# A change to a kernel

A Trainium2 kernel in Tile for eight cores. Each change is traced through the code before it is run; then its result is given, and at the end why.

## The inputs

From the reference program:

~~~python
D_MODEL = 1024
BATCH = 1
SEQ = 1024
DEPTH = 2
N_MIXERS = 2
N_CONV_LAYERS = (DEPTH + 1) // 2
N_ATTN_LAYERS = DEPTH // 2
WIDTH = D_MODEL
N_PROJ = 4
CONV_K = 3
N_DIFF_HEADS = 8
HEAD_DIM = 64
V_DIM = 2 * HEAD_DIM
N_MAPS = 2 * N_DIFF_HEADS
NUM_BUCKETS = 32
MAX_EXACT = NUM_BUCKETS // 2
REL_MAX_DIST = 128
Q_BLOCK = 128
RMS_EPS = 1e-6
kernel_name = "hybrid_shortconv_diffattn_trunk"
_drawn_inputs = setup_float32
def setup_float32(seed: int = 0) -> dict:
    key = jax.random.key(0)
    ks = jax.random.split(key, 13)
    f32 = jnp.float32
    x = jax.random.normal(ks[0], (BATCH, SEQ, D_MODEL), f32)
    norm_g = 1.0 + 0.02 * jax.random.normal(ks[1], (DEPTH, D_MODEL), f32)
    w_in = jax.random.normal(ks[2], (DEPTH, D_MODEL, N_PROJ * WIDTH), f32) * D_MODEL ** -0.5
    w_out = jax.random.normal(ks[3], (DEPTH, WIDTH, D_MODEL), f32) * WIDTH ** -0.5
    conv_w = jax.random.normal(ks[4], (N_CONV_LAYERS, WIDTH, CONV_K), f32) * CONV_K ** -0.5
    lambda_q1 = 0.1 * jax.random.normal(ks[5], (N_ATTN_LAYERS, HEAD_DIM), f32)
    lambda_k1 = 0.1 * jax.random.normal(ks[6], (N_ATTN_LAYERS, HEAD_DIM), f32)
    lambda_q2 = 0.1 * jax.random.normal(ks[7], (N_ATTN_LAYERS, HEAD_DIM), f32)
    lambda_k2 = 0.1 * jax.random.normal(ks[8], (N_ATTN_LAYERS, HEAD_DIM), f32)
    subln_g = 1.0 + 0.02 * jax.random.normal(ks[9], (N_ATTN_LAYERS, V_DIM), f32)
    rel_bias = 0.5 * jax.random.normal(ks[10], (NUM_BUCKETS, N_MAPS), f32)
    final_g = 1.0 + 0.02 * jax.random.normal(ks[11], (D_MODEL,), f32)
    return {"x": x, "norm_g": norm_g, "w_in": w_in, "w_out": w_out, "conv_w": conv_w,
            "lambda_q1": lambda_q1, "lambda_k1": lambda_k1, "lambda_q2": lambda_q2,
            "lambda_k2": lambda_k2, "subln_g": subln_g, "rel_bias": rel_bias,
            "final_g": final_g}
def setup_float32(seed=0):
    import zlib
    import numpy as np
    out = dict(_drawn_inputs(seed))
    spreads = {}
    factors = {'lambda_q1': 64.0,
     'lambda_q2': 3.051,
     'lambda_k2': 4.731,
     'subln_g': 21.768,
     'final_g': 8.003}
    for name, (base, spread) in spreads.items():
        noise = np.random.default_rng([zlib.crc32(name.encode()), seed]).standard_normal(out[name].shape)
        drawn = base * np.exp(spread * noise) if base else spread * noise
        out[name] = __import__('jax').numpy.asarray(drawn.astype(out[name].dtype))
    for name, factor in factors.items():
        out[name] = (out[name] * factor).astype(out[name].dtype)
    return out
def setup_inputs():
    return {k: jnp.asarray(v).astype(jnp.bfloat16) for k, v in setup_float32(0).items()}
~~~

## The kernel

This version passes the check below.

~~~python
import math
import ml_dtypes
import numpy as np
import concourse.bass as bass
from concourse import mybir
A = mybir.AluOpType
AF = mybir.ActivationFunctionType
AX = mybir.AxisListType.X
BF = mybir.dt.bfloat16
F32 = mybir.dt.float32
W8 = ("core_a", "core_b", "hbm")
CHUNKS = ((0, 4), (4, 8))
NT = 8
MIX = (0, 1, 2, 3)
SUBS = ((0, 0, 1), (1, 0, 2), (1, 1, 2))
EPS = 1e-6
LAMBDA_INIT = 0.8 - 0.6 * math.exp(-0.3)
MASK = -1e30
SYNC = mybir.DependencyInfo(mybir.DependencyClass.Sync, mybir.DependencyReason.DATA)
def input_shard_spec():
    return {
        "x": (None, None, W8),
        "conv_w": (None, W8, None),
        "rel_bias": (None, W8),
        "norm_g": (None, W8),
    }
def _bucket(d):
    d = np.asarray(d, np.int64)
    ds = np.maximum(d, 1).astype(np.float32)
    large = 16 + (np.log(ds / np.float32(16)) / np.float32(math.log(8)) * np.float32(16)).astype(np.int32)
    return np.where(d < 16, d, np.minimum(large, 31))
def _onehots():
    oh = np.zeros((33, 2, 384), np.float32)
    for x in range(383):
        for j, d in ((0, 255 - x), (1, x - 127)):
            if d < 0:
                oh[32, j, x] = 1.0
            else:
                oh[int(_bucket(d)), j, x] += 1.0
                oh[31, j, x] -= 1.0
    return oh.reshape(33, 768)
class Plan:
    HOP = 0.13
    def __init__(self, banks, start):
        self.tasks, self.banks, self.start, self.parts = {}, banks, start, {}
    def add(self, name, eng, dur, deps, fn, take=None, free=(), lag=0.0, at=0.0, bonus=0.0):
        assert name not in self.tasks, name
        key = name if isinstance(name, str) else " ".join(map(str, name))
        eng = MOVED.get(key, eng)
        if isinstance(dur, dict):
            dur = dur[eng]
        self.tasks[name] = dict(name=name, key=key, eng=eng, dur=dur, deps=list(deps), fn=fn, take=take, free=tuple(free),
                                lag=lag, at=at, bonus=bonus + BONUS.get(key, 0.0))
        return eng
    def split(self, name, keys):
        self.tasks[name]["take"] = (keys[0], len(keys))
        for k in keys:
            self.parts[k] = 1
    def order(self):
        T = self.tasks
        users, prio, left = {n: [] for n in T}, {}, {}
        for t in T.values():
            for d in t["deps"]:
                users[d].append(t["name"])
            for k in t["free"]:
                left[k] = left.get(k, 0) + 1
        wait = {n: len(t["deps"]) for n, t in T.items()}
        topo = [n for n in T if not wait[n]]
        for n in topo:
            for u in users[n]:
                wait[u] -= 1
                if not wait[u]:
                    topo.append(u)
        assert len(topo) == len(T)
        for n in reversed(topo):
            t = T[n]
            prio[n] = t["dur"] + t["lag"] + t["bonus"] + self.HOP + max([prio[u] for u in users[n]], default=0.0)
        size = {t["take"][0]: t["take"][1] for t in T.values() if t["take"]}
        size.update(self.parts)
        ready = {e: [] for e in self.start}
        wait = {n: len(t["deps"]) for n, t in T.items()}
        when = {n: t["at"] for n, t in T.items()}
        for n, t in T.items():
            if not wait[n]:
                ready[t["eng"]].append((when[n], -prio[n], t["key"], n))
        free_at, out, back = dict(self.start), [], []
        banks, now, todo = self.banks, 0.0, len(T)
        while todo:
            nxt = []
            for b in [b for b in back if b[0] <= now + 1e-9]:
                banks += b[1]
                back.remove(b)
            for eng, rl in ready.items():
                if free_at[eng] > now + 1e-9:
                    nxt.append(free_at[eng])
                    continue
                best = None
                for r in rl:
                    if r[0] > now + 1e-9:
                        nxt.append(r[0])
                    elif (best is None or r[1:3] < best[1:3]) and not (T[r[3]]["take"] and banks < T[r[3]]["take"][1]):
                        best = r
                if best is None:
                    continue
                rl.remove(best)
                n = best[3]
                t = T[n]
                todo -= 1
                out.append((now, n))
                end = now + t["dur"]
                free_at[eng] = end
                nxt.append(end)
                if t["take"]:
                    banks -= t["take"][1]
                for k in t["free"]:
                    left[k] -= 1
                    if not left[k]:
                        back.append((end + self.HOP, size[k]))
                for u in users[n]:
                    when[u] = max(when[u], end + t["lag"] + self.HOP)
                    wait[u] -= 1
                    if not wait[u]:
                        ready[T[u]["eng"]].append((when[u], -prio[u], T[u]["key"], u))
            nxt += [b[0] for b in back]
            nxt = [x for x in nxt if x > now + 1e-9]
            assert nxt or not todo
            now = min(nxt, default=now)
        return out
    def emit(self, fill):
        busy = self.start["PE"]
        for s, n in self.order():
            t = self.tasks[n]
            if t["eng"] == "PE":
                if s - busy > 0.5:
                    fill[0] += int((s - busy) * 0.7 / 0.2625)
                busy = s + t["dur"]
            t["fn"]()
        fill[0] = 0
BONUS = {
    "a2a0 0": -0.8, "a2a0 1": -1.5, "a2a1 0": 486.0, "a2a1 1": 150.7, "a2a1 2": -10.5, "a2d1 0": 6.8, "a2d1 1": -80.1,
    "a2d1 2": 13.8, "ad 0": 214.4, "ad 1": -3.2, "ad 3": -2.6, "ag1 0 0": 0.3, "ag1 0 1": 11.2, "ag1 1 0": 65.3, "ag1 1 1": 49.8,
    "agd 0 0": 9.9, "agd 0 1": 113.3, "agd 1 0": 22.2, "agd 2 0": 9.1, "agd1 0 0": -0.3, "agd1 0 1": 18.4, "agd1 1 0": -29.3,
    "agd1 1 1": -33.5, "agf 0 0": -3.6, "agf 0 1": 223.0, "agf 1 0": 110.4, "agf 2 0": -17.5, "av 0": 109.5, "av 1": -4.9,
    "av 3": -31.4, "av 4": 79.5, "av 5": -15.4, "av 6": 15.7, "av 7": -3.2, "b0 0": 33.9, "b0 1": -8.6, "b0' 1": -60.7,
    "c0 0": -3.9, "c0 1": -11.3, "c0' 0": -5.4, "c0' 1": -14.5, "c1 0": 4.0, "c1 1": 5.4, "cdiag": -7.4, "cf 0": 241.7,
    "cf 1": 0.6, "cf 3": -19.6, "cf 4": -107.0, "cf 5": 14.8, "cf 6": -9.1, "cf 7": -6.1, "cv 1": -12.4, "dg 0": 4.9, "dg 1": 5.5,
    "e 0 0 0": -2.2, "e 1 0 0": -17.3, "e 1 1 0": -5.9, "e 2 0 0": 156.2, "e 2 1 0": 90.9, "e 3 1 0": 4.6, "e 4 0 0": 1.5,
    "e 4 0 1": 103.0, "e 4 1 0": 23.7, "e 4 1 1": -52.4, "e 5 0 1": 19.9, "e 5 1 0": -7.9, "e 5 1 1": 55.5, "e 6 0 0": 18.6,
    "e 6 0 1": -0.3, "e 6 1 1": -15.0, "e 7 0 0": -17.2, "e 7 0 1": -18.8, "e 7 1 0": -5.2, "e 7 1 1": -17.8, "ev 0 0": -35.9,
    "ev 1 0": -12.1, "ev 3 0": -4.8, "ev 4 0": 2.1, "ev 4 4": 15.0, "ev 5 0": -8.4, "ev 5 4": -17.2, "ev 6 0": -26.7,
    "ev 7 0": -30.3, "ev 7 4": -16.9, "fo 0": 18.5, "fo 1": -168.7, "fo 2": -16.3, "hk": -3.6, "k 0": -0.5, "k 1": 7.5,
    "k' 0": 4.0, "k' 1": 8.5, "ke 0": -1.0, "le": -8.5, "ls": -2.4, "m0 0": -10.0, "m0 1": 5.7, "ms 0": 7.2, "ms 1": 7.2,
    "ms0 0": -31.6, "ms0 1": -17.2, "ms1 0": -88.8, "ms1 1": -114.2, "ms1 2": 22.6, "mx 0 0 0": 18.0, "mx 0 1 0": 5.5,
    "mx 1 0 0": 1.4, "mx 1 1 0": 19.0, "mx 2 0 0": -14.2, "mx 2 1 0": -9.1, "mx 3 0 0": 5.4, "mx 3 1 0": 16.2, "mx 4 0 0": 1.1,
    "mx 4 0 1": -24.5, "mx 4 1 0": -31.6, "mx 4 1 1": 118.1, "mx 5 0 0": 7.8, "mx 5 0 1": 0.6, "mx 5 1 0": 158.6, "mx 5 1 1": 3.1,
    "mx 6 0 0": -5.7, "mx 6 0 1": -10.0, "mx 6 1 0": 38.7, "mx 6 1 1": 8.8, "mx 7 0 0": 13.0, "mx 7 1 0": -23.6, "mx 7 1 1": 11.4,
    "na 0": 387.7, "na 1": -1.3, "na 2": 0.8, "na 3": 0.3, "na 4": 23.4, "na 5": -4.0, "na 6": -47.0, "na 7": -10.5,
    "nlam": -12.7, "nm 0": 24.6, "nm 2": -22.1, "nm 3": 127.1, "nm 4": -14.6, "nm 5": 21.3, "nm 6": 430.7, "nm 7": -0.2,
    "o 0 0": -3.1, "o 0 1": 7.7, "o 1 0": -97.6, "o 1 1": -176.3, "o 1 2": 1.9, "ob 0": -85.5, "ob 1": -25.4, "ob 2": 2.4,
    "ob 3": -3.8, "ob 4": -96.6, "ob 5": -14.9, "ob 6": -40.1, "ob 7": -4.8, "odg 0": 13.3, "odg 1": 19.2, "ot 0": -60.0,
    "ot 1": 104.4, "ot 2": 7.7, "ot 3": -21.3, "ot 4": -53.7, "ot 5": 13.0, "ot 6": -30.6, "ot 7": 5.6, "pa 0 0": 81.2,
    "pa 1 0": 20.1, "pa 3 0": 7.9, "pa 4 0": -4.5, "pa 4 4": 171.3, "pa 5 0": -5.7, "pa 5 4": -13.4, "pa 6 0": -4.6,
    "pa 6 4": 16.5, "pa 7 0": 4.9, "pa 7 4": 0.3, "pb": 14.4, "pf0 0": -2.4, "pf0 1": 16.1, "pf1 0": -151.3, "pf1 1": 25.3,
    "pf1 2": -14.5, "pr 1": 2.6, "pw 0": -1.4, "pw 1": -16.4, "pw 2": -14.3, "pw 3": 202.1, "pw 4": -69.1, "pw 5": -11.9,
    "pw 6": -27.3, "pw 7": -30.7, "pw0 0": 8.4, "pw0 1": 30.2, "pw1 0": 69.6, "pw1 1": -293.2, "pw1 2": -7.0, "q 0": -19.1,
    "q 1": -1.4, "q' 0": -0.3, "q' 1": 9.6, "qe 0": -18.8, "qe 1": -0.2, "r1 0": -12.4, "r1 1": -18.4, "r2 0": -9.1, "r2 1": -1.8,
    "rc 0": 3.3, "rc 1": 7.9, "rr 0": 138.9, "rr 1": 8.2, "rr 2": -6.9, "rr 3": 2.9, "rr 4": 20.2, "rr 5": 7.5, "rr 6": -4.8,
    "rr 7": -6.6, "s 0": 24.8, "s 1": 55.3, "s 3": 11.5, "s 5": 1.2, "s 6": 90.5, "s 7": -20.3, "sa 0": 153.8, "sa 1": -28.5,
    "sa 2": 8.3, "sa 3": 0.6, "sa 4": 68.9, "sa 5": 19.7, "sa 6": 9.7, "sa 7": -12.1, "sgf": 9.9, "sm 0": 33.9, "sm 1": 11.5,
    "sm 3": 15.0, "sm 4": 94.4, "sm 5": -9.5, "sm 6": 1.6, "sm 7": 20.7, "sq 0 0": -20.0, "sq 0 1": -30.3, "sq 1 0": 2.6,
    "sq 1 1": -38.4, "sq 1 2": -14.6, "st 0 0": -16.1, "st 0 1": -8.3, "st 1 0": 23.3, "sz 0": 9.4, "t1 1": -5.6, "th 0": 9.8,
    "ts 0": -12.2, "ts 1": 10.3, "ts 3": 8.1, "ts 4": -13.6, "ts 5": 7.8, "ts 6": 3.5, "ts 7": -3.4, "tz 0": 24.3, "tz 1": -0.3,
    "u0 0": -14.4, "u0 1": 13.2, "u0' 0": 7.1, "v 0": -19.9, "v 1": 5.2, "v' 1": -5.3, "v0 0": 11.4, "v0 1": -15.3, "ve 0": 22.6,
    "ve 1": -22.6, "x1 0": -12.8, "x1 1": -1.0, "xg 0": -0.5, "xg 1": 771.8, "xt 0": -4.2, "xt 1": -8.2, "y0 0": 116.7,
    "y0 1": -2.3, "yt 0": -122.3, "yt 1": 314.1, "yt 2": 297.7, "yt 3": 81.5, "yt 4": 385.9, "yt 5": 8.2, "yt 6": 25.4,
    "z 0": 17.6, "z 1": 31.7, "z' 0": -57.8, "z' 1": 23.3, "z0 0": 8.7, "z0 1": 18.6, "z0' 0": -4.3, "z0' 1": 9.7, "z1 0": 20.1,
    "z1 1": 8.9, "zr 0": 7.1, "zr 1": -37.2,
}
MOVED = {
    "ev 0 0": "DVE", "ev 4 4": "DVE", "ev 6 0": "DVE", "ev 6 4": "ACT", "ke 0": "ACT", "qe 0": "DVE", "qe 1": "DVE",
    "x1 0": "ACT", "x1 1": "ACT",
}
def kernel(tc, ins, outs):
    nc = tc.nc
    out = outs[0]
    G = [list(range(8))]
    PE, DVE, ACT, POOL, SP = nc.tensor, nc.vector, nc.scalar, nc.gpsimd, nc.sync
    C = len(CHUNKS)
    eye = np.eye(128, dtype=np.float32)
    cst = nc.inline_tensor(eye[::-1].astype(ml_dtypes.bfloat16), name="cst")
    ohs = nc.inline_tensor(_onehots().astype(ml_dtypes.bfloat16), name="ohs")
    scr = nc.dram_tensor("bias_scr", [2, 768], BF)
    ET = mybir.EngineType
    with tc.sbuf_pool(name="sb", bufs=1) as sb, tc.sbuf_pool(name="wk", bufs=2) as wk, \
            tc.psum_pool(name="mm", bufs=8) as pmm:
        def mm_tile(name):
            t = pmm.tile([128, 512], F32, name=name, tag="mm")
            if fill[0]:
                n, fill[0] = fill[0], 0
                warm(t[:], n)
            return t
        def warm(dst, n):
            for _ in range(n):
                PE.matmul(dst, lhsT=ones[:, 0:128], rhs=ones[:], start=True, stop=True)
        fill = [0]
        def big_tile(name):
            return mm_tile(name)[:]
        xs = [sb.tile([128, 4, 128], BF, name=f"xs{c}") for c in range(2)]
        def load_xs(c, eng):
            eng.dma_start(out=xs[c][:], in_=ins["x"][0, c * 512:(c + 1) * 512].rearrange("(p t) d -> p t d", p=128))
        idt = sb.tile([128, 128], BF, name="idt")
        flp = sb.tile([128, 128], BF, name="flp")
        cw = sb.tile([128, 3], BF, name="cw")
        ng = sb.tile([128, 2], BF, name="ng")
        load_xs(0, SP)
        ACT.dma_start(out=ng[:], in_=ins["norm_g"].rearrange("l p -> p l"))
        load_xs(1, ACT)
        ACT.dma_start(out=cw[:], in_=ins["conv_w"][0])
        ident, flip = idt[:], flp[:]
        pid = SP.partition_id()
        wi = [sb.tile([128, 4, 8, 128], BF, name=f"wi{l}") for l in range(2)]
        wo = [sb.tile([128, 8, 1024], BF, name=f"wo{l}") for l in range(2)]
        def load_wi(l, g):
            wv = ins["w_in"][l].rearrange("(k p) (g c) -> p g k c", p=128, g=4)
            return SP.dma_start(out=wi[l][:, g], in_=wv[:, g, :, bass.ds(pid * 128, 128)])
        def load_wo(l, j):
            wv = ins["w_out"][l].rearrange("(r p) d -> p r d", p=128)
            return SP.dma_start(out=wo[l][:, 2 * j:2 * j + 2], in_=wv[:, 2 * j:2 * j + 2])
        def after(ins_, dep):
            tc.add_manual_dep(ins_.ins, dep.ins.name, SYNC, reason="pace the load")
            return ins_
        load_wi(0, 3)
        POOL.memset(ident, 0.0)
        POOL.affine_select(out=ident, in_=ident, compare_op=A.not_equal, fill=1.0, base=0, pattern=[[-1, 128]], channel_multiplier=1)
        ones = sb.tile([128, 512], BF, name="ones")
        DVE.memset(ones[:], 1.0)
        mhalf = sb.tile([128, 8], F32, name="mhalf")
        DVE.memset(mhalf[:], -0.5)
        rb = sb.tile([33, 2], BF, name="rb")
        DVE.memset(rb[32:33, :], MASK)
        v0 = sb.tile([128, 2 + NT * 128], BF, name="v0")
        DVE.memset(v0[:, 0:2], 0.0)
        def shared(name, shape, dt=BF):
            return [sb.tile(shape, dt, name=f"{name}{c}") for c in range(2)]
        xall0 = shared("xall0_", [128, 8, 512])
        pall = shared("pall", [128, 8, 5], F32)
        yall0 = shared("yall0_", [128, 8, 64])
        yall1 = [sb.tile([128, 8, 64 // n], BF, name=f"yall1_{s}") for s, (c, b, n) in enumerate(SUBS)]
        xres = shared("xres", [128, 8, 64])
        xall1 = [shared(f"xall1{h}_", [128, 8, 256]) for h in range(2)]
        fall = [shared(f"fall{h}_", [128, 8, 256]) for h in range(2)]
        allbufs = [t[:] for grp in (xall0, pall, xres, yall0, yall1, *xall1, *fall) for t in grp]
        x1b = shared("x1b", [128, 512])
        qT = sb.tile([128, NT * 128], BF, name="qT")
        kT = sb.tile([128, NT * 128], BF, name="kT")
        szT = sb.tile([128, NT * 128], BF, name="szT")
        va = sb.tile([128, NT, 128], BF, name="va")
        y1 = [sb.tile([128, 512 // n], BF, name=f"y1_{s}") for s, (c, b, n) in enumerate(SUBS)]
        hk = sb.tile([128, 2, 256], BF, name="hk")
        nlam = sb.tile([128, 1], F32, name="nlam")
        with tc.collective(replica_groups=G, shared_outs=allbufs, sems=20) as cc, \
                tc.manual_schedule(engines={ET.PE, ET.DVE, ET.Activation, ET.Pool}):
            sems = iter(cc.sems)
            def allgather(dst, src, rows=False):
                s = next(sems)
                pat = "R p f -> S (R p) f" if rows else "R p f -> S p R f"
                inc = cc.remote_dma_broadcast_einops(dst, src, remote_sem=s, repeat=pat)
                cc.wait_inc(s, inc, acquire=[dst])
            def alltoall(dst, src):
                s = next(sems)
                inc = cc.remote_dma_broadcast_einops(dst, src.rearrange("p (s f) -> p s f", s=8), remote_sem=s,
                                                     rearrange="R P S F -> S P R F")
                cc.wait_inc(s, inc, acquire=[dst])
            marks = {}
            def x_stage(c, fill):
                ps = big_tile("xt")
                warm(ps, fill)
                for t in range(4):
                    PE.matmul(ps.rearrange("c (p t) -> c t p", t=4)[:, t], lhsT=xs[c][:, t], rhs=ident, start=True, stop=True)
                if c == 0:
                    DVE.tensor_copy(ngf[:], ng[:])
                w = (256, 512)[c]
                for o in range(0, 512, w):
                    xg = wk.tile([128, 512], BF, name="xg")
                    m = DVE.tensor_scalar(out=xg[:, 0:w], in0=ps[:, o:o + w], scalar1=ngf[:, 0:1], scalar2=None, op0=A.mult)
                    marks.setdefault(("xg", c), m)
                    allgather(xall0[c][:, :, o:o + w], xg[:, 0:w])
                return ps
            def x_square(c):
                sq = wk.tile([128, 4, 128], BF, name="sq")
                ACT.activation(out=sq[:], in_=xs[c][:], func=AF.Square)
                return sq
            def x_sums(c, sq):
                sm = wk.tile([128, 5], F32, name="xsum")
                DVE.tensor_copy(sm[:, 4:5], ngf[:, 1:2])
                marks["row", c] = DVE.reduce_sum(out=sm[:, 0:4], in_=sq[:], axis=AX)
                allgather(pall[c][:], sm[:])
            def x_keep(c, ps):
                xT = wk.tile([128, 512], BF, name="xT")
                ACT.activation(out=by_owner(xT[:], c), in_=by_token(ps[:], c), func=AF.Copy)
                return xT
            def by_token(ap, c):
                return ap if c == 0 else ap.rearrange("p (b s f) -> p b s f", b=2, s=8)
            def by_owner(ap, c):
                return ap if c == 0 else ap.rearrange("p (s b f) -> p b s f", b=2, s=8)
            ngf = sb.tile([128, 2], F32, name="ngf")
            sqA = x_square(0)
            psA = x_stage(0, 4)
            after(load_wi(0, 1), marks["xg", 0])
            x_sums(0, sqA)
            after(load_wi(0, 2), marks["row", 0])
            after(load_wi(0, 0), marks["row", 0])
            sqB = x_square(1)
            psB = x_stage(1, 1)
            x_sums(1, sqB)
            xTA = x_keep(0, psA)
            xTB = x_keep(1, psB)
            zw = big_tile("warm")
            warm(zw, 9)
            alltoall(xres[0][:], xTA[:])
            alltoall(xres[1][:], xTB[:])
            for j in range(4):
                after(load_wo(0, j), marks["row", 1])
            oh = sb.tile([33, 768], BF, name="oh")
            lam4 = sb.tile([128, 4, 64], BF, name="lam4")
            sg = sb.tile([128, 1], BF, name="sg")
            fgp = {n: sb.tile([128, 512 // n], BF, name=f"fgp{n}") for n in (1, 2)}
            after(SP.dma_start(out=oh[:], in_=ohs[:]), marks["row", 1])
            after(SP.dma_start(out=rb[0:32, :], in_=ins["rel_bias"][:, :]), marks["row", 1])
            after(SP.dma_start(out=sg[:], in_=ins["subln_g"].rearrange("o d -> d o")), marks["row", 1])
            for i, n in enumerate(("lambda_q1", "lambda_k1", "lambda_q2", "lambda_k2")):
                after(SP.dma_start(out=lam4[:, i], in_=ins[n][:, :].to_broadcast([128, 64])), marks["row", 1])
            after(SP.dma_start(out=flp[:], in_=cst[:]), marks["row", 1])
            def load_fgp(m):
                for n, g in fgp.items():
                    f, w = 64 // n, 512 // n
                    for q in range(2 * n):
                        after(SP.dma_start(out=g[q * f:(q + 1) * f],
                                           in_=ins["final_g"][q * w:(q + 1) * w].unsqueeze(0).to_broadcast([f, w])), m)
            folds = {n: sb.tile([128, 128], F32, name=f"fold{n}") for n in (1, 2)}
            id2 = sb.tile([128, 64], BF, name="id2")
            id4 = sb.tile([128, 32], BF, name="id4")
            DVE.tensor_tensor(out=id2[:], in0=ident[:, 0:64], in1=ident[:, 64:128], op=A.add)
            DVE.tensor_tensor(out=id4[:], in0=id2[:, 0:32], in1=id2[:, 32:64], op=A.add)
            for n, m in ((1, id2), (2, id4)):
                DVE.tensor_scalar(out=folds[n][:].rearrange("p (q f) -> p q f", q=2 * n), in0=m[:].unsqueeze(1).to_broadcast([128, 2 * n, 64 // n]),
                                  scalar1=1.0 / 1024.0, scalar2=None, op0=A.mult)
            cdiag = sb.tile([128, 3, 128], BF, name="cdiag")
            cwf = sb.tile([128, 3], F32, name="cwf")
            g1 = pall[0][:, :, 4]
            sgf = sb.tile([128, 1], F32, name="sgf")
            P = Plan(8, {"PE": 14.5, "DVE": 15.0, "ACT": 15.0, "POOL": 14.5, "DMA": 17.0})
            N5 = 0.2625
            X = {}
            def sbt(key, shape, dt=BF, name=None, bufs=None):
                kw = {} if bufs is None else {"bufs": bufs}
                X[key] = wk.tile(shape, dt, name=name or key[0], **kw)
                return X[key]
            def tt(eng, out, a, b, op=A.mult):
                return eng.tensor_tensor(out=out, in0=a, in1=b, op=op)
            def act(out, in_, func=AF.Copy, **kw):
                return ACT.activation(out=out, in_=in_, func=func, **kw)
            def gate0(g, c, dst, ks):
                for k in ks:
                    m = PE.matmul(dst, lhsT=wi[0][:, g, k], rhs=xall0[c][:, k], start=(k == 0), stop=(k == 7))
                return m
            def gate1(g, c, dst, ks):
                for k in ks:
                    if c == 0:
                        d = dst.rearrange("p (r f) -> p r f", r=8)
                        xv = xall1[k // 4][c][:].rearrange("p r (k f) -> p r k f", k=4)[:, :, k % 4]
                    else:
                        d = dst.rearrange("p (b r f) -> p b r f", b=2, r=8)
                        xv = xall1[k // 4][c][:].rearrange("p r (k b f) -> p k b r f", k=4, b=2)[:, k % 4]
                    PE.matmul(d, lhsT=wi[1][:, g, k], rhs=xv, start=(k == 0), stop=(k == 7))
            def gate(name, c, l, g, deps, deps2=(), at=0.0):
                def half(ks):
                    def f():
                        if 0 in ks:
                            X[name, c] = big_tile(name)
                        r = (gate0 if l == 0 else gate1)(g, c, X[name, c], ks)
                        marks[name, c] = r
                    return f
                P.add((name, c), "PE", 4 * N5, deps, half(range(0, 4)), take=((name, c), 1), at=at)
                P.add((name + "'", c), "PE", 4 * N5, [(name, c), *deps2], half(range(4, 8)))
            def z0_half(h):
                def f():
                    if h == 0:
                        X["z0", 0] = big_tile("z0")
                    sl = slice(h * 256, (h + 1) * 256)
                    for k in range(8):
                        PE.matmul(X["z0", 0][:, sl], lhsT=wi[0][:, 3, k], rhs=xall0[0][:, k, sl], start=(k == 0), stop=(k == 7))
                return f
            def move(name, eng, cols, deps, dst, src, free, scale=1.0):
                e = P.add(name, eng, {"ACT": 0.06 + cols * 0.00083, "DVE": 0.13 + cols * 0.00094}, deps, None, free=free)
                if e == "ACT":
                    f = lambda: act(dst(), src(), scale=scale)
                elif scale == 1.0:
                    f = lambda: DVE.tensor_copy(dst(), src())
                else:
                    f = lambda: DVE.tensor_scalar(out=dst(), in0=src(), scalar1=scale, scalar2=None, op0=A.mult)
                P.tasks[name]["fn"] = f
            def rsqrt_own(tag, c, ss_dep, pre):
                def pf():
                    X["pf" + tag, c] = mm_tile("pf")
                    PE.matmul(X["pf" + tag, c][:, 0:1], lhsT=pre[:], rhs=X["ss" + tag, c][:], start=True, stop=True)
                P.add(("pf" + tag, c), "PE", 0.15, [ss_dep], pf, take=(("pf" + tag, c), 1))
                def ms():
                    m = sbt(("oms", c), [128, 1], F32)
                    DVE.tensor_scalar(out=m[:], in0=X["pf" + tag, c][:, 0:1], scalar1=EPS, scalar2=None, op0=A.add)
                P.add(("ms" + tag, c), "DVE", 0.07, [("pf" + tag, c)], ms, free=[("pf" + tag, c)])
                def pw():
                    tt(POOL, sbt(("orn" + tag, c), [128, 1], F32)[:], X["oms", c][:], mhalf[:, 0:1], A.pow)
                P.add(("pw" + tag, c), "POOL", 0.51, [("ms" + tag, c)], pw, lag=0.05)
            def collective(name, c, deps, fn, lag, bonus=0.0):
                P.add((name, c), "POOL", 0.06, deps, fn, lag=lag, bonus=bonus)
            def f_cw():
                DVE.tensor_scalar(out=cwf[:], in0=cw[:], scalar1=0.5, scalar2=None, op0=A.mult)
                for j in range(3):
                    DVE.tensor_scalar(out=cdiag[:, j], in0=ident, scalar1=cwf[:, j:j + 1], scalar2=None, op0=A.mult)
            P.add("cdiag", "DVE", 0.7, [], f_cw, at=17.8)
            def f_pb():
                X["pb"] = mm_tile("pb")
                PE.matmul(X["pb"][0:2, 0:384], lhsT=rb[:], rhs=oh[:, 0:384], start=True, stop=True)
            P.add("pb", "PE", 0.2, [], f_pb, take=("pb", 1), at=34.0)
            def f_gs():
                gs = wk.tile([2, 384], BF, name="gs")
                DVE.tensor_copy(gs[:], X["pb"][0:2, 0:384])
                SP.dma_start(out=scr[:, 0:384], in_=gs[:])
                for m in range(2):
                    SP.dma_start(out=hk[:, m], in_=bass.AP(tensor=scr, offset=m * 768, ap=[[1, 128], [1, 256]]))
            P.add("hk", "DVE", 0.47, ["pb"], f_gs, lag=6.0, free=["pb"])
            def f_lpr():
                tt(DVE, sbt("lpr", [128, 2, 64], F32, "lpr")[:], lam4[:, 0:4:2], lam4[:, 1:4:2])
            P.add("lpr", "DVE", 0.2, [], f_lpr, at=35.0)
            P.add("ls", "DVE", 0.2, ["lpr"], lambda: DVE.reduce_sum(out=sbt("ls", [128, 2], F32, "ls")[:], in_=X["lpr"][:], axis=AX))
            P.add("le", "ACT", 0.1, ["ls"], lambda: act(sbt("le", [128, 2], F32, "le")[:], X["ls"][:], AF.Exp))
            P.add("nlam", "DVE", 0.07, ["le"], lambda: DVE.scalar_tensor_tensor(
                out=nlam[:], in0=X["le"][:, 1:2], scalar=-LAMBDA_INIT, in1=X["le"][:, 0:1], op0=A.add, op1=A.subtract))
            P.add("sgf", "DVE", 0.07, [], lambda: DVE.tensor_scalar(
                out=sgf[:], in0=sg[:], scalar1=0.5 * (1.0 - LAMBDA_INIT), scalar2=None, op0=A.mult), at=35.0)
            def layer0(c):
                ax = (14.7, 23.4)[c]
                ar = (16.6, 23.6)[c]
                if c == 0:
                    P.add(("z0", 0), "PE", 4 * N5, [], z0_half(0), take=(("z0", 0), 1), at=ax)
                    P.add(("z0'", 0), "PE", 4 * N5, [("z0", 0)], z0_half(1), at=ax + 1.5)
                else:
                    gate("z0", c, 0, 3, [], at=ax)
                gate("c0", c, 0, 1, [], at=max(ax, 17.7))
                gate("u0", c, 0, 2, [], at=max(ax, 19.2))
                gate("b0", c, 0, 0, [], at=max(ax, 20.7))
                def ms():
                    tot, m = sbt(("tot", c), [128, 4], F32), sbt(("ms", c), [128, 4], F32)
                    DVE.reduce_sum(out=tot[:], in_=pall[c][:, :, 0:4].rearrange("p r t -> p t r"), axis=AX)
                    DVE.tensor_scalar(out=m[:], in0=tot[:], scalar1=1.0 / 1024.0, scalar2=EPS, op0=A.mult, op1=A.add)
                P.add(("ms", c), "DVE", 0.35, [], ms, at=ar)
                P.add(("rc", c), "POOL", 1.0, [("ms", c)], lambda: tt(
                    POOL, sbt(("rc", c), [128, 4], F32)[:], X["ms", c][:], mhalf[:, 0:4], A.pow))
                P.add(("dg", c), "DVE", 0.6, [("rc", c)], lambda: tt(
                    DVE, sbt(("dg", c), [128, 4, 128])[:], ident.unsqueeze(1).to_broadcast([128, 4, 128]),
                    X["rc", c][:].unsqueeze(2).to_broadcast([128, 4, 128])))
                def pr():
                    p = X["pr", c] = mm_tile("pr")
                    PE.matmul(p[:], lhsT=ones[:, 0:128], rhs=X["dg", c][:].rearrange("p t f -> p f t"), start=True, stop=True)
                P.add(("pr", c), "PE", N5, [("dg", c)], pr, take=(("pr", c), 1))
                P.add(("r1", c), "ACT", 0.48, [("pr", c)], lambda: act(sbt(("r1", c), [128, 512])[:], X["pr", c][:]), free=[("pr", c)])
                P.add(("r2", c), "ACT", 0.48, [("pr", c)], lambda: act(sbt(("r2", c), [128, 512])[:], X["pr", c][:], AF.Square), free=[("pr", c)])
                P.add(("z1", c), "DVE", 0.6, [("r1", c), ("z0'", c)], lambda: tt(
                    DVE, sbt(("z1", c), [128, 512])[:], X["z0", c], X["r1", c][:]), free=[("z0", c)])
                P.add(("th", c), "ACT", 0.52, [("z1", c)], lambda: act(sbt(("th", c), [128, 512])[:], X["z1", c][:], AF.Tanh, scale=0.5))
                P.add(("zr", c), "DVE", 0.34, [("z1", c)], lambda: tt(DVE, sbt(("zr", c), [128, 512])[:], X["z1", c][:], X["r1", c][:]))
                P.add(("t1", c), "DVE", 0.6, [("th", c), ("zr", c)], lambda: DVE.scalar_tensor_tensor(
                    out=sbt(("t1", c), [128, 512])[:], in0=X["th", c][:], scalar=1.0, in1=X["zr", c][:], op0=A.add, op1=A.mult))
                P.add(("c1", c), "DVE", 0.6, [("r2", c), ("c0'", c)], lambda: tt(
                    DVE, sbt(("c1", c), [128, 512])[:], X["c0", c], X["r2", c][:]), free=[("c0", c)])
                o = c * 512
                P.add(("v0", c), "DVE", 0.6, [("c1", c), ("u0'", c)], lambda: tt(
                    DVE, v0[:, o + 2:o + 514], X["u0", c], X["c1", c][:]), free=[("u0", c)])
                def cv():
                    p = X["cv", c] = mm_tile("cv")
                    for j in range(3):
                        PE.matmul(p[:], lhsT=cdiag[:, j], rhs=v0[:, o + j:o + j + 512], start=(j == 0), stop=(j == 2))
                P.add(("cv", c), "PE", 3 * N5, [("v0", c), "cdiag"] + ([("v0", 0)] if c else []), cv, take=(("cv", c), 1))
                P.add(("m0", c), "DVE", 0.6, [("cv", c), ("t1", c)], lambda: tt(
                    DVE, sbt(("m0", c), [128, 512])[:], X["cv", c][:], X["t1", c][:]), free=[("cv", c)])
                def fy():
                    y = tt(DVE, by_owner(sbt(("y0", c), [128, 512])[:], c), by_token(X["b0", c], c), by_token(X["m0", c][:], c))
                    for g in ((0, 1, 2), (3,))[c]:
                        after(load_wi(1, g), y)
                P.add(("y0", c), "DVE", 0.6, [("m0", c), ("b0'", c)], fy, free=[("b0", c)])
                collective("a2a0", c, [("y0", c)], lambda: alltoall(yall0[c][:], X["y0", c][:]), (3.0, 2.0)[c])
            def out_proj(l, c, deps, at=0.0, sub=None):
                s = c if l == 0 else sub
                c, b, n = (c, 0, 1) if l == 0 else SUBS[sub]
                Q, F = 2 * n, 64 // n
                W = 1024 // Q
                def mm():
                    ps = X["o", l, s] = big_tile("o")[:, 0:W]
                    if l == 0:
                        for j in range(4):
                            for h in range(2):
                                PE.matmul(ps[h * 64:(h + 1) * 64, j * 128:(j + 1) * 128], lhsT=xres[c][:, h * 4 + j], rhs=ident,
                                          start=(j == 0), stop=False)
                    elif n == 1:
                        PE.matmul(ps, lhsT=ident, rhs=x1b[c][:], start=True, stop=False)
                    else:
                        for q in range(4):
                            r = (q // 2) * 64 + b * 32
                            PE.matmul(ps[q * 32:(q + 1) * 32, :], lhsT=ident[:, r:r + 32],
                                      rhs=x1b[c][:, (q % 2) * 256:(q % 2 + 1) * 256], start=True, stop=False,
                                      tile_position=(0, q * 32))
                    ya = yall0[c] if l == 0 else yall1[s]
                    for k in range(8):
                        for q in range(Q):
                            PE.matmul(ps[q * F:(q + 1) * F, :], lhsT=ya[:, k], rhs=wo[l][:, k, q * W:(q + 1) * W],
                                      start=False, stop=(k == 7), tile_position=(0, q * F))
                P.add(("o", l, s), "PE", 2.5 / n, deps, mm, take=(("o", l, s), 1), at=at)
                def sq():
                    a = sbt(("ss%d" % l, s), [128, 1], F32)
                    act(sbt("osq", [128, 512], BF, "osq")[:, 0:W], X["o", l, s], AF.Square, accum_out=a[:])
                P.add(("sq", l, s), "ACT", 0.2 + 0.4 / n, [("o", l, s)], sq, free=[("o", l, s)])
                rsqrt_own(str(l), s, ("sq", l, s), folds[n])
            def next_x(c):
                move(("x1", c), "DVE", 512, [("o", 0, c)], lambda: x1b[c][:], lambda: X["o", 0, c], free=[("o", 0, c)])
                P.add(("odg", c), "DVE", 0.17, [("pw0", c)], lambda: DVE.tensor_scalar(
                    out=sbt(("odg", c), [128, 128])[:], in0=ident, scalar1=X["orn0", c][:, 0:1], scalar2=None, op0=A.mult))
                def xt():
                    pt = X["xt", c] = mm_tile("x1t")
                    for j in range(4):
                        PE.matmul(pt[:, j * 128:(j + 1) * 128], lhsT=x1b[c][:, j * 128:(j + 1) * 128], rhs=X["odg", c][:], start=True, stop=True)
                P.add(("xt", c), "PE", 0.27, [("x1", c), ("odg", c)], xt, take=(("xt", c), 1))
                def xg():
                    g = sbt(("xg1", c), [128, 8, 64])
                    m = DVE.tensor_tensor(out=g[:].rearrange("p (h j) f -> p j h f", h=2),
                                          in0=X["xt", c][:].rearrange("p (j h f) -> p j h f", j=4, h=2),
                                          in1=g1.rearrange("p (h j) -> p j h", h=2).unsqueeze(3).to_broadcast([128, 4, 2, 64]),
                                          op=A.mult)
                    if c == 1:
                        for j in range(4):
                            after(load_wo(1, j), m)
                        load_fgp(m)
                P.add(("xg", c), "DVE", 0.6, [("xt", c)], xg, free=[("xt", c)])
                for h in range(2):
                    P.add(("ag1", c, h), "POOL", 0.06, [("xg", c)] + [("ag1", c, 0)] * h, lambda h=h: allgather(
                        xall1[h][c][:], X["xg1", c][:, 4 * h:4 * h + 4].rearrange("p k f -> p (k f)")))
                    P.add(("agd1", c, h), "DMA", 1.46, [("ag1", c, h)], lambda: None, lag=0.8)
            def proj1(c):
                sl = slice(c * 512, (c + 1) * 512)
                gate("q", c, 1, 0, [("agd1", c, 0)], [("agd1", c, 1)])
                gate("k", c, 1, 1, [("agd1", c, 0)], [("agd1", c, 1)])
                gate("z", c, 1, 3, [("agd1", c, 0)], [("agd1", c, 1)])
                move(("qe", c), "ACT", 512, [("q'", c)], lambda: qT[:, sl], lambda: X["q", c], free=[("q", c)], scale=0.125)
                move(("ke", c), ("DVE", "ACT")[c], 512, [("k'", c)], lambda: kT[:, sl], lambda: X["k", c], free=[("k", c)])
                P.add(("tz", c), "ACT", 0.48, [("z'", c)], lambda: act(sbt(("tz", c), [128, 512])[:], X["z", c], AF.Tanh, scale=0.5), free=[("z", c)])
                P.add(("sz", c), "DVE", 0.6, [("tz", c)], lambda: DVE.scalar_tensor_tensor(
                    out=szT[:, sl], in0=X["tz", c][:], scalar=1.0, in1=X["z", c], op0=A.add, op1=A.mult), free=[("z", c)])
                def v(h2):
                    def f():
                        if h2 == 0:
                            X["v", c] = big_tile("v")
                        for t in range(2 * h2, 2 * h2 + 2):
                            for k in range(8):
                                if c == 1:
                                    b, j = divmod(t, 2)
                                    xv = xall1[k // 4][c][:].rearrange("p r (k b f) -> p k b r f", k=4, b=2)
                                    for q in range(4):
                                        PE.matmul(X["v", c][q * 32:(q + 1) * 32, t * 128:(t + 1) * 128], lhsT=xv[:, k % 4, b, 4 * j + q],
                                                  rhs=wi[1][:, 2, k], start=(k == 0), stop=(k == 7), tile_position=(0, q * 32))
                                    continue
                                for h in range(2):
                                    PE.matmul(X["v", c][h * 64:(h + 1) * 64, t * 128:(t + 1) * 128],
                                              lhsT=xall1[k // 4][c][:, 2 * t + h, (k % 4) * 64:(k % 4 + 1) * 64], rhs=wi[1][:, 2, k],
                                              start=(k == 0), stop=(k == 7))
                    return f
                P.add(("v", c), "PE", 1.1, [("agd1", c, 1)], v(0), take=(("v", c), 1))
                P.add(("v'", c), "PE", 1.1, [("v", c)], v(1))
                move(("ve", c), "ACT", 512, [("v'", c)], lambda: va[:, 4 * c:4 * c + 4],
                     lambda: X["v", c].rearrange("p (t f) -> p t f", t=4), free=[("v", c)])
            def attn(t):
                c = t // 4
                s, j = next((s, t % (4 // n)) for s, (e, b, n) in enumerate(SUBS) if e == c and (t % 4) // (4 // n) == b)
                kw = (t + 1) * 128
                qk = [("qe", c)] + [("ke", j) for j in range(c + 1)] + ["hk"]
                nb = (t + 4) // 4
                def scores(ms):
                    def f():
                        tiles = {(m, b): big_tile("sp") for m in ms for b in range(nb)}
                        for (m, b), x in tiles.items():
                            X["sp", t, m, b] = x
                        sbt(("nm", t), [128, 2], F32, "nm", 4)
                        sbt(("sm", t), [128, 2], F32, "sm", 4)
                        if nb == 2:
                            sbt(("nb", t), [128, 2, 2], F32, "nb", 4)
                            sbt(("sb", t), [128, 2, 2], F32, "sb", 4)
                        for b in range(nb):
                            b0, b1 = b * 512, min(b * 512 + 512, kw)
                            lo = max(b0, (t - 1) * 128)
                            for m in ms:
                                p = slice(m * 64, m * 64 + 64)
                                PE.matmul(tiles[m, b][:, 0:b1 - b0], lhsT=qT[p, t * 128:(t + 1) * 128], rhs=kT[p, b0:b1],
                                          start=True, stop=(lo >= b1))
                            if lo < b1:
                                for m in ms:
                                    PE.matmul(tiles[m, b][:, lo - b0:b1 - b0], lhsT=flip, rhs=hk[:, m, lo - (t - 1) * 128:b1 - (t - 1) * 128],
                                              start=False, stop=True)
                    return f
                def exp(m, b):
                    def f():
                        if ("p", t, m) not in X:
                            sbt(("p", t, m), [128, 1024], BF, f"p{m}", 6)
                        b0, b1 = b * 512, min(b * 512 + 512, kw)
                        s = X["sm", t][:, m:m + 1] if nb == 1 else X["sb", t][:, b, m:m + 1]
                        act(X["p", t, m][:, b0:b1], X["sp", t, m, b][:, 0:b1 - b0], AF.Exp, bias=X["nm", t][:, m:m + 1], accum_out=s)
                    return f
                def mx(m, b):
                    def f():
                        w = min(512, kw - b * 512)
                        o = X["nm", t][:, m:m + 1] if nb == 1 else X["nb", t][:, b, m:m + 1]
                        DVE.tensor_reduce(out=o, in_=X["sp", t, m, b][:, 0:w], axis=AX, op=A.max, negate=True)
                    return f
                w_ = [min(512, kw - b * 512) for b in range(nb)]
                lead = [("nm", t + 1)] if 4 <= t < 7 else []
                P.add(("s", t), "PE", kw * N5 / 512 + 0.3, qk + lead, scores((0, 1)), take=(("s", t), 2 * nb))
                for b in range(nb):
                    for m in range(2):
                        P.add(("mx", t, m, b), "DVE", 0.06 + w_[b] * 0.00106, [("s", t)], mx(m, b))
                        P.add(("e", t, m, b), "ACT", 0.2 + w_[b] * 0.00085, [("nm", t)], exp(m, b), free=[("s", t, m, b)])
                P.split(("s", t), [("s", t, m, b) for m in range(2) for b in range(nb)])
                mxs = [("mx", t, m, b) for m in range(2) for b in range(nb)]
                P.add(("nm", t), "DVE", 0.07 if nb == 2 else 0.0, mxs, (lambda: tt(
                    DVE, X["nm", t][:], X["nb", t][:, 0], X["nb", t][:, 1], A.min)) if nb == 2 else (lambda: None))
                es = [("e", t, m, b) for m in range(2) for b in range(nb)]
                P.add(("sm", t), "DVE", 0.07 if nb == 2 else 0.0, es, (lambda: tt(
                    DVE, X["sm", t][:], X["sb", t][:, 0], X["sb", t][:, 1], A.add)) if nb == 2 else (lambda: None))
                def rr():
                    DVE.reciprocal(sbt(("rr", t), [128, 2], F32, "rr", 4)[:], X["sm", t][:])
                P.add(("rr", t), "DVE", 0.08, [("sm", t)], rr)
                P.add(("cf", t), "DVE", 0.13, [("rr", t), "nlam"], lambda: DVE.scalar_tensor_tensor(
                    out=sbt(("cf", t), [128, 1], F32, "cf", 4)[:], in0=X["rr", t][:, 1:2], scalar=nlam[:, 0:1],
                    in1=X["sm", t][:, 0:1], op0=A.mult, op1=A.mult))
                P.add(("ts", t), "DVE", 0.13 + kw * 0.00026, [("cf", t)], lambda: DVE.tensor_scalar(
                    out=X["p", t, 1][:, :kw], in0=X["p", t, 1][:, :kw], scalar1=X["cf", t][:, 0:1], scalar2=None, op0=A.mult))
                if t in MIX:
                    P.add(("ad", t), "POOL", 0.14 + kw * 0.0019, [("ts", t)], lambda: tt(
                        POOL, X["p", t, 0][:, :kw], X["p", t, 0][:, :kw], X["p", t, 1][:, :kw], A.add))
                evs = []
                for b in range(0, t + 1, 4):
                    n = min(4, t + 1 - b)
                    def mix(b=b, n=n):
                        pa = X["pa", t, b] = mm_tile("pa")
                        if ("aT", t) not in X:
                            sbt(("aT", t), [128, 1024], BF, "aT", 4)
                        for j in range(n):
                            d, sl = pa[:, j * 128:(j + 1) * 128], slice((b + j) * 128, (b + j + 1) * 128)
                            PE.matmul(d, lhsT=X["p", t, 0][:, sl], rhs=ident, start=True, stop=(t in MIX))
                            if t not in MIX:
                                PE.matmul(d, lhsT=X["p", t, 1][:, sl], rhs=ident, start=False, stop=True)
                    P.add(("pa", t, b), "PE", n * N5 / (4 if t in MIX else 2), [("ad" if t in MIX else "ts", t)], mix, take=(("pa", t, b), 1))
                    move(("ev", t, b), "ACT", n * 128, [("pa", t, b)], lambda b=b, n=n: X["aT", t][:, b * 128:(b + n) * 128],
                         lambda b=b, n=n: X["pa", t, b][:, 0:n * 128], free=[("pa", t, b)])
                    evs.append(("ev", t, b))
                def av():
                    po = X["po", t] = mm_tile("po")
                    for k in range(t + 1):
                        PE.matmul(po[:, 0:128], lhsT=X["aT", t][:, k * 128:(k + 1) * 128], rhs=va[:, k], start=(k == 0), stop=(k == t))
                P.add(("av", t), "PE", (t + 1) * N5 / 4, evs + [("ve", j) for j in range(c + 1)], av, take=(("po", t), 1))
                def sq():
                    act(sbt("jk", [128, 128], BF, "jk")[:], X["po", t][:, 0:128], AF.Square, scale=X["rr", t][:, 0:1],
                        accum_out=sbt(("as", t), [128, 1], F32, "ass", 4)[:])
                P.add(("sa", t), "ACT", 0.35, [("av", t)], sq)
                P.add(("na", t), "DVE", 0.07, [("sa", t)], lambda: DVE.tensor_scalar(
                    out=sbt(("am", t), [128, 1], F32, "ams", 4)[:], in0=X["as", t][:], scalar1=1.0 / 128.0, scalar2=EPS, op0=A.mult, op1=A.add))
                P.add(("pw", t), "POOL", 0.51, [("na", t)], lambda: tt(
                    POOL, sbt(("rn", t), [128, 1], F32, "arn", 4)[:], X["am", t][:], mhalf[:, 0:1], A.pow))
                P.add(("ob", t), "DVE", 0.32, [("pw", t)], lambda: DVE.tensor_scalar(
                    out=sbt(("ob", t), [128, 128], BF, "ob", 4)[:], in0=X["po", t][:, 0:128], scalar1=X["rr", t][:, 0:1],
                    scalar2=X["rn", t][:, 0:1], op0=A.mult, op1=A.mult), free=[("po", t)])
                def ot():
                    pt = X["ot", t] = mm_tile("ot")
                    PE.matmul(pt[:, 0:128], lhsT=X["ob", t][:], rhs=ident, start=True, stop=True)
                P.add(("ot", t), "PE", 0.1, [("ob", t)], ot, take=(("ot", t), 1))
                P.add(("yt", t), "DVE", 0.27, [("ot", t), ("sz", c), "sgf"], lambda: DVE.scalar_tensor_tensor(
                    out=y1[s][:, j * 128:(j + 1) * 128], in0=X["ot", t][:, 0:128], scalar=sgf[:, 0:1],
                    in1=szT[:, t * 128:(t + 1) * 128], op0=A.mult, op1=A.mult), free=[("ot", t)])
            def finish(s):
                c, b, n = SUBS[s]
                W = 512 // n
                P.add(("fo", s), "DVE", 0.13 + 0.53 / n, [("pw1", s)], lambda: DVE.scalar_tensor_tensor(
                    out=sbt(("fo", s), [128, W])[:], in0=X["o", 1, s], scalar=X["orn1", s][:, 0:1], in1=fgp[n][:],
                    op0=A.mult, op1=A.mult), free=[("o", 1, s)])
                bufs = (fall[0][0], fall[1][0]) if n == 1 else (fall[b][1],)
                for h, buf in enumerate(bufs):
                    P.add(("agf", s, h), "POOL", 0.06, [("fo", s)], lambda h=h, buf=buf: allgather(
                        buf[:], X["fo", s][:, h * 256:(h + 1) * 256]))
                    P.add(("agd", s, h), "DMA", 1.46, [("agf", s, h)], lambda: None, lag=1.0)
                    def store(h=h, buf=buf):
                        f = 64 // n
                        tok = out[0, c * 512 + b * 256:c * 512 + b * 256 + 512 // n]
                        for q in range(2 * n):
                            o = q * W + h * 256
                            SP.dma_start(out=tok[:, o:o + 256].rearrange("(r p) d -> p r d", r=8), in_=buf[q * f:(q + 1) * f])
                    P.add(("st", s, h), "DMA", 1.6, [("agd", s, h)] + [("st", s, 0)] * h, store, lag=2.0)
            for c in range(2):
                layer0(c)
                out_proj(0, c, [("a2a0", c)], at=31.0)
                next_x(c)
                proj1(c)
            for t in range(NT):
                attn(t)
            for s, (c, b, n) in enumerate(SUBS):
                k = 4 // n
                P.add(("a2a1", s), "POOL", 0.06, [("yt", 4 * c + b * k + i) for i in range(k)],
                      lambda s=s: alltoall(yall1[s][:], y1[s][:]))
                P.add(("a2d1", s), "DMA", 0.3, [("a2a1", s)], lambda: None, lag=1.6)
                out_proj(1, c, [("a2d1", s)], at=66.0, sub=s)
                finish(s)
            P.emit(fill)
~~~

## The check

Each version is built for the chip and then run in the instruction-level simulator with its race detector on. The run must end, and the outputs must be finite and agree with the reference within bounds. A version can fail by a data race, a semaphore race, a deadlock, NaN or inf, wrong values, a read of memory that it has not written, or a refusal by the build. The simulator fills memory that was never written with NaN and refuses most reads of bytes that still belong to an earlier tile. Tile gives a tile its slot at its first write; tiles of one tag take their slots in the order in which the code first writes them, while other ready work may be reordered; a deadlock over slots is found when the kernel is built.

## Change 1, to the kernel above

~~~diff
--- before.py
+++ after.py
@@ -47,10 +47,10 @@
         assert name not in self.tasks, name
         key = name if isinstance(name, str) else " ".join(map(str, name))
         eng = MOVED.get(key, eng)
-        if isinstance(dur, dict):
-            dur = dur[eng]
+        alts = dur if isinstance(dur, dict) else {eng: dur}
+        dur = alts[eng]
         self.tasks[name] = dict(name=name, key=key, eng=eng, dur=dur, deps=list(deps), fn=fn, take=take, free=tuple(free),
-                                lag=lag, at=at, bonus=bonus + BONUS.get(key, 0.0))
+                                lag=lag, at=at, alts=alts, bonus=bonus + BONUS.get(key, 0.0))
         return eng
     def split(self, name, keys):
         self.tasks[name]["take"] = (keys[0], len(keys))
@@ -179,7 +179,7 @@
 MOVED = {
     "ev 0 0": "DVE", "ev 4 4": "DVE", "ev 6 0": "DVE", "ev 6 4": "ACT", "ke 0": "ACT", "qe 0": "DVE", "qe 1": "DVE",
     "x1 0": "ACT", "x1 1": "ACT",
-}
+ "rr 0": "POOL", "na 0": "POOL", "ts 0": "POOL", "ts 3": "POOL", "rr 7": "POOL", "na 7": "POOL", }
 def kernel(tc, ins, outs):
     nc = tc.nc
     out = outs[0]
@@ -633,13 +633,15 @@
                 es = [("e", t, m, b) for m in range(2) for b in range(nb)]
                 P.add(("sm", t), "DVE", 0.07 if nb == 2 else 0.0, es, (lambda: tt(
                     DVE, X["sm", t][:], X["sb", t][:, 0], X["sb", t][:, 1], A.add)) if nb == 2 else (lambda: None))
-                def rr():
-                    DVE.reciprocal(sbt(("rr", t), [128, 2], F32, "rr", 4)[:], X["sm", t][:])
-                P.add(("rr", t), "DVE", 0.08, [("sm", t)], rr)
-                P.add(("cf", t), "DVE", 0.13, [("rr", t), "nlam"], lambda: DVE.scalar_tensor_tensor(
-                    out=sbt(("cf", t), [128, 1], F32, "cf", 4)[:], in0=X["rr", t][:, 1:2], scalar=nlam[:, 0:1],
-                    in1=X["sm", t][:, 0:1], op0=A.mult, op1=A.mult))
-                P.add(("ts", t), "DVE", 0.13 + kw * 0.00026, [("cf", t)], lambda: DVE.tensor_scalar(
+                def small(name, durs, deps, f):
+                    e = P.add((name, t), "DVE", durs, deps, None)
+                    P.tasks[name, t]["fn"] = lambda: f({"DVE": DVE, "POOL": POOL}[e])
+                small("rr", {"DVE": 0.08, "POOL": 0.3}, [("sm", t)], lambda e: tt(
+                    e, sbt(("rr", t), [128, 1], F32, "rr", 4)[:], ones[:, 0:1], X["sm", t][:, 0:1], A.divide))
+                P.add(("cf", t), "DVE", 0.13, [("sm", t), "nlam"], lambda: DVE.tensor_scalar(
+                    out=sbt(("cf", t), [128, 1], F32, "cf", 4)[:], in0=X["sm", t][:, 0:1], scalar1=X["sm", t][:, 1:2],
+                    scalar2=nlam[:, 0:1], op0=A.divide, op1=A.mult))
+                small("ts", {"DVE": 0.13 + kw * 0.00026, "POOL": 0.14 + kw * 0.001}, [("cf", t)], lambda e: e.tensor_scalar(
                     out=X["p", t, 1][:, :kw], in0=X["p", t, 1][:, :kw], scalar1=X["cf", t][:, 0:1], scalar2=None, op0=A.mult))
                 if t in MIX:
                     P.add(("ad", t), "POOL", 0.14 + kw * 0.0019, [("ts", t)], lambda: tt(
@@ -668,8 +670,8 @@
                 def sq():
                     act(sbt("jk", [128, 128], BF, "jk")[:], X["po", t][:, 0:128], AF.Square, scale=X["rr", t][:, 0:1],
                         accum_out=sbt(("as", t), [128, 1], F32, "ass", 4)[:])
-                P.add(("sa", t), "ACT", 0.35, [("av", t)], sq)
-                P.add(("na", t), "DVE", 0.07, [("sa", t)], lambda: DVE.tensor_scalar(
+                P.add(("sa", t), "ACT", 0.35, [("av", t), ("rr", t)], sq)
+                small("na", {"DVE": 0.07, "POOL": 0.11}, [("sa", t)], lambda e: e.tensor_scalar(
                     out=sbt(("am", t), [128, 1], F32, "ams", 4)[:], in0=X["as", t][:], scalar1=1.0 / 128.0, scalar2=EPS, op0=A.mult, op1=A.add))
                 P.add(("pw", t), "POOL", 0.51, [("na", t)], lambda: tt(
                     POOL, sbt(("rn", t), [128, 1], F32, "arn", 4)[:], X["am", t][:], mhalf[:, 0:1], A.pow))
~~~

### Trace

1. The diff, hunk by hunk.
 - `Plan.add`: `alts` holds the duration table, `dur = alts[eng]`; no buffer is touched.
 - `MOVED`: rr 0, na 0, ts 0, ts 3, rr 7 and na 7 go to POOL.
 - `small`: builds a task whose function receives the engine object.
 - `rr`: tag "rr" shrinks from [128, 2] to [128, 1], computed as `ones / sm[:, 0:1]`.
 - `cf`: now sm0 / sm1 * nlam, depending on sm and nlam rather than rr.
 - `ts`: same operands, engine selectable.
 - `sa`: gains dependency ("rr", t). `na`: engine selectable.
 - No PSUM tag, collective or semaphore count changes.

2. Does `alts[eng]` hold for moved tasks with plain durations? `eng = MOVED.get(key, eng)` runs first, then `{eng: dur}`, so the lookup matches ("x1 0" on ACT goes through `move`, a dict with ACT and DVE). The new names "rr", "na", "ts" all have "POOL" in their dicts. Key ("rr", 0) joins to "rr 0". `alts` is not read later. Closed.

3. Do the closures bind correctly? `attn(t)` is a function, so `t` and `kw` are per call. `small` sets `P.tasks[name, t]["fn"]` after `P.add` returned the moved engine in its local `e`. The lambda's own parameter `e` is the engine object. `order()` never calls `fn`, and `emit` runs after all are set. Closed.

4. Are the values the same? Before: rr1 * nlam * sm0 with rr1 = 1/sm1. Now (sm0 / sm1) * nlam. `ts` scales map 1 by that, and the mixture is p0 + cf*p1, later multiplied by rr column 0 = 1/sm0. That gives p0/sm0 + nlam*p1/sm1, as before. Remaining readers of rr are `sq` (`scale=X["rr", t][:, 0:1]`) and `ob` (`scalar1=X["rr", t][:, 0:1]`), both column 0, so width 1 suffices. No one reads column 1. The sums are at least about 1, because the row maximum contributes exp(0), so no division by zero arises.

5. Who writes rr before its readers? cf used to order rr ahead of the chain; that edge is gone. `sa` now lists ("rr", t), so the tile exists in X before `sq` is emitted. `ob` follows pw, na, sa and so rr. For t = 0 the rr writer is POOL and the reader ACT; the tile dependency gives the wait. Likewise cf lists "sm" directly, and for nb = 1 sm has no instruction of its own but depends on both exps, which write `X["sm", t][:, m:m + 1]`.

6. Are the POOL operands legal? The Trainium skill states that GPSIMD cannot touch PSUM. rr reads `ones` and sm, na reads `as`, ts reads p1 and cf: all are SBUF tiles from `wk` or `sb`. `po` is still read by ACT and DVE only. Shapes: rr is [128,1] from [128,1] bf16 and [128,1] fp32; the engine converts. POOL already runs elementwise `tensor_tensor` with `A.pow` and `A.add`; the skill gives no list of ALU functions on POOL, so divide there rests on the same elementwise path. For cf on DVE, scalar1 (sm) and scalar2 (nlam) are both fp32 and so share a dtype, as the skill requires for two pointer scalars. No instruction with accumulation is added.

7. Is ts then ad on POOL ordered? For t = 3, ts writes `p1[:, :512]` and ad reads the same bytes. The skill warns that consecutive Pool instructions do not synchronise different cores; each core here reads its own 16 partitions, and the dependency between the two tile accesses is tracked. The in-place ts has identical input and output ranges. For t = 0, 128 columns, the same applies. Ordered.

8. Slot deadlock: can rr 7 on POOL block itself? Tag "rr" has 4 slots. `lead` makes s 6, s 5, s 4 follow nm 7, nm 6, nm 5, so the expected writing order is tiles 0 to 3 in some order, then 7, 6, 5, 4. rr 7 would then need the first early tile released, that is its `ob`, which needs its `pw` on POOL. If rr 7 stood ahead of that pw in the POOL order, POOL would wait on itself.

9. Priorities decide that. Chunk 0 tasks carry "a2a1 0" 486.0 and downstream bonuses "agf 0 1" 223.0 and "agd 0 1" 113.3; the tail from a2a1 0 sums to about 575. With yt 1 at 314.1 and ot 1 at 104.4, pw 1 is around 950. The subset of tile 7 has "a2a1 2" -10.5 and small downstream bonuses, so rr 7 is far lower. rr 7 is ready only after four exps of tile 7, about 0.63 each in the plan, which themselves rank below chunk 0 exps on ACT. The mx tasks of tiles 7 and 6 rank high (nm 6 is 430.7, a chain near 1060) and can delay chunk 0 DVE tasks, but they are bounded by PE scores and banks. The order therefore strongly favours early pw and ob first; an exact simulation by hand is not formed.

10. Tag "sm" (4 slots) is now held until rr as well as cf. `sm 7` on DVE needs the first early sm released. rr 0 (bonus 138.9, then sa 0 153.8 and na 0 387.7) is high on POOL; rr 1 to 3 rank around 830 to 930 on DVE, above sm 7, and become ready earlier. rr 4, 5, 6 and 7 precede no further sm allocation. No cycle appears.

11. Tags "cf", "ams", "p1": cf 7 would wait on the first early ts, possibly ts 0 or ts 3 on POOL, whose inputs are chunk 0 only; am 7 on POOL waits for an early pw on POOL, an earlier and higher ranked task. p1 has 6 slots, so tile 5 waits on an early pa. PSUM takes remain counted by `banks`, and a take is emitted only after its frees, so the changed order keeps to 8 banks.

12. Do collectives move? All cores emit the same order, each takes `next(sems)` at emission, and the count of collectives is unchanged. Longer POOL work only delays issue.

13. Weighing: no certain fault was found. The riskiest new access is rr 7's write on POOL into a recycled slot, with step 9's ranking placing the needed pw before it; the residual risk is a slot deadlock, then refusal of divide on POOL. The sm and rr reads are closed by `[("av", t), ("rr", t)]`. The forecast is a pass.

Verdict before the run: it passes the check (chance of passing: 82 in 100).

### Result

The version was refused by the build.

~~~text
AssertionError: tensor_tensor on nc.gpsimd: divide with in0 dt.bfloat16, in1 dt.float32 and out dt.float32 has no Pool-engine datapath: with a floating-point out the Pool engine runs only pow, or add, subtract and mult on floating-point inputs (neuron-cc: NCC_IBIR766 "the Pool engine only supports pow/add/subtract/mult for float TensorTensor", or NCC_IXCG966 / NCC_IXCG083 when in0 is a 32- or 64-bit integer); use nc.vector.tensor_tensor
~~~

## Trying a fix

The message refuses a `tensor_tensor` divide on `nc.gpsimd` with in0 bfloat16, in1 float32 and out float32. That is the new `rr` line: in0 is `ones[:, 0:1]` (BF), in1 is `X["sm", t][:, 0:1]` (F32), out is the F32 tile `rr`. The `MOVED` entries for "rr 0" and "rr 7" give `small` the engine POOL, so `A.divide` is emitted there. With a floating-point output that engine runs only pow, or add, subtract and mult on floating-point inputs, so a float32 `ones` would not help. A repair has to supply 1/sm0 on POOL through an allowed function: sm0 to the power -1, with a float32 exponent tile like `mhalf`. Sending rr 0 and rr 7 back to DVE would give up part of the change. The other divide, in `cf`, is fixed on DVE; `ts` and `na` on POOL use only mult and add.

~~~diff
--- before.py
+++ after.py
@@ -237,4 +237,6 @@
         mhalf = sb.tile([128, 8], F32, name="mhalf")
         DVE.memset(mhalf[:], -0.5)
+        mone = sb.tile([128, 1], F32, name="mone")
+        DVE.memset(mone[:], -1.0)
         rb = sb.tile([33, 2], BF, name="rb")
         DVE.memset(rb[32:33, :], MASK)
@@ -637,6 +639,11 @@
                     e = P.add((name, t), "DVE", durs, deps, None)
                     P.tasks[name, t]["fn"] = lambda: f({"DVE": DVE, "POOL": POOL}[e])
-                small("rr", {"DVE": 0.08, "POOL": 0.3}, [("sm", t)], lambda e: tt(
-                    e, sbt(("rr", t), [128, 1], F32, "rr", 4)[:], ones[:, 0:1], X["sm", t][:, 0:1], A.divide))
+                def recip(e):
+                    r, d = sbt(("rr", t), [128, 1], F32, "rr", 4)[:], X["sm", t][:, 0:1]
+                    if e is POOL:
+                        tt(e, r, d, mone[:], A.pow)
+                    else:
+                        tt(e, r, ones[:, 0:1], d, A.divide)
+                small("rr", {"DVE": 0.08, "POOL": 0.3}, [("sm", t)], recip)
                 P.add(("cf", t), "DVE", 0.13, [("sm", t), "nlam"], lambda: DVE.tensor_scalar(
                     out=sbt(("cf", t), [128, 1], F32, "cf", 4)[:], in0=X["sm", t][:, 0:1], scalar1=X["sm", t][:, 1:2],
~~~

The pow takes float32 inputs and output on POOL, as `rc` and `pw` already do, and sm0 is positive, so the result is its reciprocal. The task order is unchanged and `mone` adds 4 bytes per partition before padding. What the refusal may have hidden is a refusal of the DVE divides or of `tensor_scalar` on POOL for `ts` and `na`, or a slot deadlock around rr 7; the trace's ranking speaks against the last. A pass is likelier than not. Chance of passing: 80 in 100.

The patched version stopped with an error in the simulator.

~~~text
concourse.bass_interp.WorkerFailure: Worker process crashed during simulation: 1 (exit code 1), 2 (exit code 1), 3 (exit code 1), 5 (exit code 1), 6 (exit code 1), 7 (exit code 1), 8 (exit code 1)
Worker 1 raised NotImplementedError: DVE TensorScalarPtr wait:S[Activation_88]>=18 out=[dt.float32@cf_677_set:[[1, 128], [1, 1]]] in=[dt.float32@sm_615_set:[[2, 128], [1, 1]], dt.float32@sm_615_set+1:[[2, 128], [1, 1]], dt.float32@nlam_163_set:[[1, 128], [1, 1]]] op0=AluOpType.divide reverse0=False op1=AluOpType.mult reverse1=False apply_transpose=False is_tensor_scalar_addr=False is_scalar_tensor_tensor=False is_tensor_tensor_scan=False negate_second_output=False  update:S[DVE_88]++1 layer=timed_kernel: divide has no VectorE implementation on trn2 (neuron-cc rejects it); use GpSimd
(The other workers' errors are in this exception's `raised`, and on stderr.)
~~~

### A second try, on top of the first

The first fault is gone: the build accepted the pow on POOL, and another fault that it hid now shows. The first patch fell short in leaving the change's other divides standing. The new message says that divide has no VectorE implementation on trn2. The instruction it names writes `cf` from `sm`, `sm+1` and `nlam`: that is the new `cf` line, `tensor_scalar` with `op0=A.divide` on DVE. The same slip stands in the DVE branch of `recip`, used by rr 1 to 6. The message's "use GpSimd" does not serve that branch: the build already refused a float `tensor_tensor` divide on POOL. A repair has to form both quotients on DVE without divide. `DVE.reciprocal` did so in the passing kernel; `cf` needs its own reciprocal of column 1, so that it stays independent of rr as the change intended.

~~~diff
--- before.py
+++ after.py
@@ -644,9 +644,12 @@
                         tt(e, r, d, mone[:], A.pow)
                     else:
-                        tt(e, r, ones[:, 0:1], d, A.divide)
+                        DVE.reciprocal(r, d)
                 small("rr", {"DVE": 0.08, "POOL": 0.3}, [("sm", t)], recip)
-                P.add(("cf", t), "DVE", 0.13, [("sm", t), "nlam"], lambda: DVE.tensor_scalar(
-                    out=sbt(("cf", t), [128, 1], F32, "cf", 4)[:], in0=X["sm", t][:, 0:1], scalar1=X["sm", t][:, 1:2],
-                    scalar2=nlam[:, 0:1], op0=A.divide, op1=A.mult))
+                def coef():
+                    DVE.reciprocal(sbt(("cr", t), [128, 1], F32, "cr", 4)[:], X["sm", t][:, 1:2])
+                    DVE.scalar_tensor_tensor(
+                        out=sbt(("cf", t), [128, 1], F32, "cf", 4)[:], in0=X["cr", t][:], scalar=nlam[:, 0:1],
+                        in1=X["sm", t][:, 0:1], op0=A.mult, op1=A.mult)
+                P.add(("cf", t), "DVE", 0.13, [("sm", t), "nlam"], coef)
                 small("ts", {"DVE": 0.13 + kw * 0.00026, "POOL": 0.14 + kw * 0.001}, [("cf", t)], lambda e: e.tensor_scalar(
                     out=X["p", t, 1][:, :kw], in0=X["p", t, 1][:, :kw], scalar1=X["cf", t][:, 0:1], scalar2=None, op0=A.mult))
~~~

No divide remains, and both DVE instructions stand in the passing kernel in the same form. The planned duration 0.13 is kept, so the plan's task order, which the build accepted without a slot deadlock, stays as it was. Tag "cr" adds four slots of 4 bytes before padding, each read by the next DVE instruction. The remaining risk is a refusal or race in `ts` or `na` on POOL, which may show only now; that seems small. Chance of passing: 87 in 100.

The patched version passed the check.

The run confirms that the patched version builds and gives right values in the simulator; it was not run on a chip. The patch cures both faults: rr 0 and rr 7 stay on POOL through pow, and `cf` stays independent of rr. It gives up forming `cf` in one instruction, and the plan still counts 0.13 for its two. No run tested the second try's two replacements, in `recip` and in `cf`, apart.

## Why change 1 failed

Two rules decide the case, and both come from the messages. With a floating-point out, Pool `tensor_tensor` runs only pow, or add, subtract and mult on floating-point inputs. On trn2 VectorE has no divide at all, so the change's form of rr fails on either engine, and its `cf`, which stays on DVE, fails there. Before the change the quotients came from `DVE.reciprocal` and multiplications, and no `A.divide` stood in the kernel.

The trace in hindsight. Step 6 went wrong twice. It reached the right instruction and asked whether its operands were legal, then closed on "divide there rests on the same elementwise path". That inferred divide from `A.pow` and `A.add`. The kernel before the change shows Pool `tensor_tensor` only with pow (`rc`, `pw`) and add (`ad`), and divide nowhere, so the operation was new as well as the engine. For `cf` on DVE the step checked only that the two pointer scalars share a dtype, and never asked whether VectorE has a divide; the first try named a refusal of the DVE divides as a risk, but left them standing. Step 13 did rank "refusal of divide on POOL", but behind a slot deadlock, and left the DVE divides out.

Step 8 calls the writing order of tiles 7, 6, 5, 4 expected. `lead` orders only the score tasks `s`; it does not fix the order of the rr writes. Step 9's chain near 1060 does not recount: along the highest path from nm 6 the printed bonuses sum to about 780, and the durations on that path add only tens. The patched version built without a slot deadlock, so the conclusion of steps 8 to 11 held for its task order.

Step 11 names the wrong reader for p1: for the tiles in `MIX`, `pa` reads only map 0, so the last reader of an early p1 is `ad` on Pool, and tile 5 would wait on that. Step 13 credits `[("av", t), ("rr", t)]` with closing the sm reads, but that list orders only av and rr before `sa`; the sm reads in rr and `cf` are ordered by their own ("sm", t). The algebra of step 4 and the column readers it lists are sound.

To carry over. When a change brings in a new ALU operation, check it and its dtypes against the list of every engine that it may run on: a floating-point Pool `tensor_tensor` runs pow, add, subtract and mult, and not divide, and VectorE on trn2 has no divide either. On VectorE a quotient can be formed from a reciprocal and a multiplication; on Pool the reciprocal of a positive value can be a pow with exponent -1.
